# A change to a kernel

A Trainium2 kernel in raw Bass. Each change is traced through the code before it is run; then its result is given, and at the end why.

## The inputs

From the reference program:

~~~python
D_MODEL = 1024
BATCH = 1
SEQ = 512
DEPTH = 2
CHUNK = 64
Q_BLOCK = 128
DSA_Q_BLOCK = 64
ROPE_THETA = 10000.0
HEAD_DIM = 64
LN_EPS = 1e-5
DIFF_HEADS = 4
DIFF_V_DIM = 2 * HEAD_DIM
DSA_HEADS = 8
IDX_HEADS = 4
DSA_TOPK_MAX = 256
IDX_W_SCALE = (IDX_HEADS * HEAD_DIM) ** -0.5
FOX_HEADS = 8
N_BRANCH = 3
BRANCH_WIDTH = 512
N_EXPERTS = 32
N_GROUPS = 4
EXPERTS_PER_GROUP = N_EXPERTS // N_GROUPS
TOP_K = 2
D_EXPERT = 512
MOE_BLOCK = 128
DEEPNORM_ALPHA = (2 * DEPTH) ** 0.25
DEEPNORM_BETA = (8 * DEPTH) ** -0.25
DIFF_QK_WIDTH = DIFF_HEADS * 2 * HEAD_DIM
DIFF_V_WIDTH = DIFF_HEADS * DIFF_V_DIM
DSA_WIDTH = DSA_HEADS * HEAD_DIM
IDX_Q_WIDTH = IDX_HEADS * HEAD_DIM
FOX_WIDTH = FOX_HEADS * HEAD_DIM
IN_SPLITS = (DIFF_QK_WIDTH, DIFF_QK_WIDTH, DIFF_V_WIDTH,
             DSA_WIDTH, DSA_WIDTH, DSA_WIDTH,
             IDX_Q_WIDTH, HEAD_DIM, IDX_HEADS,
             FOX_WIDTH, FOX_WIDTH, FOX_WIDTH, FOX_HEADS,
             N_BRANCH * D_MODEL)
def setup_inputs(seed: int = 0) -> dict:
    key = jax.random.key(seed)
    ks = jax.random.split(key, 20)
    def nrm(k, shape, scale):
        return jax.random.normal(k, shape, jnp.float32) * scale
    x = nrm(ks[0], (BATCH, SEQ, D_MODEL), 1.0)
    offset = jax.random.randint(ks[1], (BATCH, 1), 0, SEQ, dtype=jnp.int32)
    positions = offset + jnp.arange(SEQ, dtype=jnp.int32)[None, :]
    return {
        'x': x,
        'positions': positions,
        'ln_in_g': 1.0 + nrm(ks[2], (D_MODEL,), 0.02),
        'ln_in_b': nrm(ks[3], (D_MODEL,), 0.02),
        'w_in': nrm(ks[4], (DEPTH, D_MODEL, IN_WIDTH), D_MODEL ** -0.5),
        'b_forget': 3.0 + nrm(ks[5], (DEPTH, FOX_HEADS), 0.5),
        'diff_lam': nrm(ks[6], (DEPTH, 4, HEAD_DIM), 0.1),
        'diff_norm_g': 1.0 + nrm(ks[7], (DEPTH, DIFF_V_DIM), 0.02),
        'w_br': nrm(ks[8], (DEPTH, N_BRANCH, BRANCH_WIDTH, D_MODEL),
                    BRANCH_WIDTH ** -0.5 * DEEPNORM_BETA),
        'w_o': nrm(ks[9], (DEPTH, D_MODEL, D_MODEL), D_MODEL ** -0.5 * DEEPNORM_BETA),
        'ln1_g': 1.0 + nrm(ks[10], (DEPTH, D_MODEL), 0.02),
        'ln1_b': nrm(ks[11], (DEPTH, D_MODEL), 0.02),
        'w_router': nrm(ks[12], (D_MODEL, N_EXPERTS), D_MODEL ** -0.5),
        'b_router': nrm(ks[13], (N_EXPERTS,), 0.01),
        'w_gate': nrm(ks[14], (DEPTH, N_EXPERTS, D_MODEL, D_EXPERT), D_MODEL ** -0.5),
        'w_up': nrm(ks[15], (DEPTH, N_EXPERTS, D_MODEL, D_EXPERT), D_MODEL ** -0.5),
        'w_down': nrm(ks[16], (DEPTH, N_EXPERTS, D_EXPERT, D_MODEL),
                      D_EXPERT ** -0.5 * DEEPNORM_BETA),
        'ln2_g': 1.0 + nrm(ks[17], (DEPTH, D_MODEL), 0.02),
        'ln2_b': nrm(ks[18], (DEPTH, D_MODEL), 0.02),
    }
def setup_inputs(seed=0):
    import zlib
    import numpy as np
    out = dict(_drawn_inputs(seed))
    spreads = {}
    factors = {'diff_norm_g': 3.552}
    for name, (base, spread) in spreads.items():
        noise = np.random.default_rng([zlib.crc32(name.encode()), seed]).standard_normal(out[name].shape)
        drawn = base * np.exp(spread * noise) if base else spread * noise
        out[name] = __import__('jax').numpy.asarray(drawn.astype(out[name].dtype))
    for name, factor in factors.items():
        out[name] = (out[name] * factor).astype(out[name].dtype)
    return out
~~~

## The kernel

This version passes the check below. Parts that the changes do not touch are left out, as marked.

~~~python
import math
from contextlib import ExitStack
import numpy as np
import concourse.bass as bass
from concourse import mybir
ALU = mybir.AluOpType
ACT = mybir.ActivationFunctionType
AX = mybir.AxisListType
F32 = mybir.dt.float32
BF16 = mybir.dt.bfloat16
I32 = mybir.dt.int32
F32R = mybir.dt.float32r
U32 = mybir.dt.uint32
P = 128
T = 512
NT = T // P
D = 1024
KD = D // P
# ... lines 19 to 27 left out
NEXP = 32
# ... lines 29 to 32 left out
BW = 512
KB = BW // P
# ... lines 35 to 38 left out
BRANCHES = ("f", "d", "s")
WBR = dict(d=0, s=1, f=2)
PAIRS = 4
NSTEP = PAIRS * NT
Q_ORDER = (0, 3, 1, 2)
CAP = 64
NOV = (2 * T - 1) // CAP
OVQ = (T - 1) // CAP
NBLK = NEXP + NOV
EPT = 8
NTURN = NEXP // EPT
RING = 4
MRING = 3
XRING = RING + 4
PIECE = 4096
# ... lines 54 to 60 left out
    def __init__(self, book, name, sem, turns=NTURN):
        self.book, self.sem, self.turns = book, sem, turns
# ... lines 63 to 66 left out
    def tick(self, key=None, by=1):
        s = self.book.scope
        self.n[s] += by
        if key is not None:
            self.marks[key] = (s, self.n[s])
        return by
# ... lines 73 to 86 left out
    def at(self, key, l=0, i=NTURN - 1):
        s, n = self.marks.get(key, ("pre", 0))
        return self.value(s, n, l, i)
# ... lines 90 to 104 left out
        self.read = read
def trunk(nc, book, ins, out):
# ... lines 107 to 109 left out
    C = CAP
    h_rows = nc.dram_tensor("h_rows", [T, D], F32).ap()
    y_halves = nc.dram_tensor("y_halves", [2 * T * 2, D // 2], F32).ap()
    with ExitStack() as ctx:
        def sb(name, shape, dt=F32):
            return ctx.enter_context(nc.sbuf_tensor(name, shape, dt))
        def signal(name, turns=NTURN):
            return Signal(book, name, ctx.enter_context(nc.semaphore(name)), turns)
        ps = ctx.enter_context(nc.psum_tensor("ps", [P, 8, 512], F32))
        bank = [Bank(book, b, ps[:, b, :], ctx.enter_context(nc.semaphore(f"bank{b}_full")),
                     ctx.enter_context(nc.semaphore(f"bank{b}_read"))) for b in range(8)]
        h = sb("h", [P, NT, D])
        with nc.sbuf_tensor("xslot", [P, 2, PIECE], F32) as xslot:
            pass
        hT_hi, hT_lo = sb("hT_hi", [P, KD, T], F32R), sb("hT_lo", [P, KD, T], F32R)
        with nc.sbuf_tensor("wslot", [P, PIECE], F32) as wslot:
            pass
        w_hi, w_lo = sb("w_hi", [P, 2, UNIT], F32R), sb("w_lo", [P, 2, UNIT], F32R)
# ... lines 128 to 134 left out
        c0 = P + C + NEXP
        half_less = cf[:, c0 + 3:c0 + 4]
        place = cf[:, c0 + 4:c0 + 4 + 2 * NT].rearrange("p (k t) -> p k t", k=2)
        inv_freq, sign_half, m_half = cf[:, c0:c0 + 1], cf[:, c0 + 1:c0 + 2], cf[:, c0 + 2:c0 + 3]
# ... lines 139 to 141 left out
        WRW = KD * NEXP + P - NEXP
        wr_hi, wr_lo = sb("wr_hi", [P, WRW], F32R), sb("wr_lo", [P, WRW], F32R)
        br = sb("br", [P, NEXP])
        b_f = sb("b_f", [P, 1])
        lamw = sb("lamw", [P, 8])
        laminit = sb("laminit", [P, 2])
        norm_g = sb("norm_g", [P, P])
        iw = sb("iw", [P, NT, IDX_H])
        small = sb("small", [P, 36])
# ... lines 151 to 156 stand in the diff
        v = scr[:, 4096:6144].rearrange("p (b t) -> p b t", t=T)
        yT = scr[:, 6144:10240].rearrange("p (b t) -> p b t", t=T)
        iqT = scr[:, 6144:7168].rearrange("p (b t) -> p b t", t=T)
        ikT = scr[:, 7168:7680]
        oT = scr[:, 10240:12288].rearrange("p (b t) -> p b t", t=T)
        pbuf = scr[:, 12288:14336].rearrange("p (n j k) -> p n j k", n=2, j=2)
        z = [scr[:, 12288:12800], scr[:, 12800:13312]]
# ... lines 164 to 170 stand in the diff
        ffx, ffe = scr[0:8, 15360:15872], scr[0:8, 15872:16384]
        lamv = scr[:, 7680:7936].rearrange("p (a d) -> p a d", d=HD)
        score3 = sb("score3", [P, T])
        score = {1: scr[:, 7936:8192], 2: scr[:, 9216:9600], 3: score3[:, :]}
        cT, c_rest = scr[0:8, 10240:10752], scr[0:8, 10752:11264]
        c_part = scr[0:8, 11264:11520].bitcast(BF16)
        c_parts = scr[0:CROWS, 9728:9984].bitcast(BF16)
# ... lines 178 to 183 stand in the diff
        got = [[scr[:, 6144 + (2 * t + k) * 1024:6144 + (2 * t + k + 1) * 1024] for k in range(2)] for t in range(NT)]
        xT = [scr[:, 10240 + n * KD * C:10240 + (n + 1) * KD * C].rearrange("p (k c) -> p k c", c=C) for n in range(2)]
        act_g = [scr[C:2 * C, 11264 + n * DE:11264 + (n + 1) * DE] for n in range(2)]
        hid = [scr[C:2 * C, 12288 + n * DE:12288 + (n + 1) * DE] for n in range(2)]
        hidT = [scr[:, 13312 + n * FE * C:13312 + (n + 1) * FE * C].rearrange("p (k c) -> p k c", c=C) for n in range(2)]
        RT = 14336
# ... lines 190 to 233 left out
        idle = ctx.enter_context(nc.semaphore("idle"))
# ... lines 235 to 258 left out
        lam_prod = signal("lam_prod")
        lam_exp = signal("lam_exp")
        cum_ready = signal("cum_ready")
        keep_ready = signal("keep_ready")
        max_ready = signal("max_ready")
        p_ready = signal("p_ready")
        ssq_ready = signal("ssq_ready")
# ... lines 266 to 271 stand in the diff
        rows_written = signal("rows_written")
        xin_land = [signal(f"xin_land{n}") for n in range(2)]
        y_stored = [signal(f"y_stored{n}") for n in range(2)]
        ysb_free = [signal(f"ysb_free{n}") for n in range(2)]
        got_land = [signal(f"got_land{t}") for t in range(NT)]
        got_used = signal("got_used")
# ... lines 278 to 293 left out
        pieces = ["idx"]
        for b in BRANCHES:
            pieces += [b + "q", b + "k", b + "v", b + "g0", b + "g1", b + "br"]
        pieces += ["wo0", "wo1"]
        in_slot = {name: n % MRING for n, name in enumerate(pieces)}
        slots = [ring[:, s, :] for s in range(RING)]
        slots += [xslot[:, 0, :], xslot[:, 1, :], scr[:, 0:PIECE], wslot[:, :]]
        def cols(slot, k0=KD):
# ... lines 302 to 311 stand in the diff
                return w[:, 2 * q:2 * q + 2, :]
            return w[:, :, q * P:(q + 1) * P]
        def unit_part(part, name, q):
            k, c = raw_unit(name, q).shape[1:]
            return part[:, unit_no[name, q] % 2, 0:k * c].rearrange("p (k c) -> p k c", c=c)
        def unit_end(name, q):
            if name == "idx":
# ... lines 319 to 324 stand in the diff
        def wait_unit_used(eng, name, q, l):
            key = unit_end(name, q)
            if key is None:
                eng.wait_ge(unit_used.sem, unit_used.at((name, q), l))
            else:
# ... lines 330 to 337 stand in the diff
            return (5, 7)[n % 2] if br == "d" else 7
        def pt_bank(br, j):
            return 4 if br == "d" else 4 + j
        def width(t):
            return (t + 1) * P
        def tile_of(n):
            return Q_ORDER[n % NT]
        def tok(t):
            return slice(t * P, (t + 1) * P)
        with nc.Block() as block:
# ... lines 348 to 375 left out
            def _(sp):
# ... lines 377 to 389 left out
                with sp.Fori(0, DEPTH) as l:
                    book.scope = "layer"
                    one = bass.ds(l, 1)
                    def multiplied(key, i=NTURN - 1):
                        b = book.where.get(key, 0)
                        sp.wait_ge(bank[b].full.sem, bank[b].full.at(key, l, i))
                        alone(sp)
                    def released(name):
                        if name in last_reader:
                            multiplied(last_reader[name])
# ... lines 400 to 402 left out
                    for n, name in enumerate(pieces):
                        s = in_slot[name]
# ... lines 405 to 414 left out
                        if n >= MRING:
                            released(pieces[n - MRING])
# ... lines 417 to 423 left out
                        elif name[1:] == "br":
                            parts = [(w_br[one, WBR[name[0]]].rearrange("o (k p) c -> p (o k) c", p=P), cols(s, KB))]
                        elif name[:2] == "wo":
                            r0 = int(name[2]) * BW
                            parts = [(w_o[one, r0:r0 + BW, :].rearrange("o (k p) c -> p (o k) c", p=P), cols(s, KB))]
                        else:
                            c = COL[name] if name in COL else COL["g"] + WBR[name[0]] * D + int(name[2]) * BW
                            parts = [(w_in[one, :, c:c + BW].rearrange("o (k p) c -> p (o k) c", p=P), cols(s))]
# ... lines 432 to 434 left out
                        s, m = expert_slot(n // 3, n % 3), n % 3
                        src = (w_gate, w_up, w_down)[m][one, e].rearrange("o q p c -> p (o q c)")
                        sp.dma_start(slots[s], src).then_inc(land[s].sem, land[s].tick(key, 16))
                    def used(n, i=NTURN - 1):
                        multiplied(("y", n // 3) if n % 3 == 2 else ("gu", n // 3), i)
                    for n in range(XRING):
# ... lines 441 to 447 stand in the diff
                            sp.wait_ge(y_ready.sem, y_ready.at("y", l))
                            alone(sp)
                        else:
                            multiplied("router")
                        expert_piece(n, ("first", n), slice(n // 3, n // 3 + 1))
                    with sp.Fori(0, NTURN - 1) as i:
# ... lines 454 to 459 left out
                    for n in range(3 * EPT - XRING):
# ... lines 461 to 463 left out
                        expert_piece(after, None, slice(e, e + 1))
                    multiplied(("y", EPT - 1))
# ... lines 466 to 469 left out
            def _(pe):
                mm = nc.tensor.matmul
                turn = {"pj": 0}
                def free(b, l=0, i=0):
                    pe.wait_ge(bank[b].read, bank[b].full.now(l, i))
                def filled(ins, b, key):
                    book.where[key] = b
                    ins.then_inc(bank[b].full.sem, bank[b].full.tick(key))
                def in_sbuf(b, key, l=0, i=NTURN - 1):
                    pe.wait_ge(bank[b].read, bank[b].full.at(key, l, i))
                def transpose_tile(key, t, l=0):
                    pe.wait_ge(h_ready.sem, h_ready.at((key, t), l))
                    for half in range(2):
                        b = 2 * (t % 2) + half
                        free(b, l)
# ... lines 485 to 492 left out
                def split_product(out, a, b, first, last):
                    mm(out, a[0], b[1], start=first, stop=False)
                    mm(out, a[1], b[0], start=False, stop=False)
                    return mm(out, a[0], b[0], start=False, stop=last)
                def unit(name, q, l):
                    pe.wait_ge(lo_ready.sem, lo_ready.at((name, q), l))
                    parts = [unit_part(part, name, q) for part in (w_hi, w_lo)]
                    return lambda k, c=slice(None): [part[:, k, c] for part in parts]
                def hT(k, c=slice(None)):
                    return hT_hi[:, k, c], hT_lo[:, k, c]
                def project(key, l, name, q, b=None):
# ... lines 504 to 506 left out
                    w = unit(name, q, l)
                    free(b, l)
                    for k in range(KD):
                        ins = split_product(bank[b].t, w(k), hT(k), k == 0, k == KD - 1)
# ... lines 511 to 514 left out
                def landed(name, l):
                    s = in_slot[name]
                    pe.wait_ge(land[s].sem, land[s].at(name, l))
                def index_logits(l):
                    projected(["iq0", "iq1", "ik"], l, "idx")
                    w = unit("idx", 3, l)
                    b = turn["pj"] % 4
                    turn["pj"] += 1
                    free(b, l)
                    for k in range(KD):
                        ins = split_product(bank[b].t[0:IDX_W - 352, :], w(k), hT(k), k == 0, k == KD - 1)
                    filled(ins, b, "iwff")
                    pe.wait_ge(roped.sem, roped.at("ik", l))
                    for t in range(1, NT):
                        if t == 2:
                            pe.wait_ge(iwT_ready.sem, iwT_ready.at("iwT", l))
                            alone(pe)
                            free(6, l)
# ... lines 533 to 537 left out
                        for hd in range(IDX_H):
                            free(hd, l)
                            rows = slice(HD * (hd % 2), HD * (hd % 2) + HD)
                            ins = mm(bank[hd].t[:, 0:width(t)], iqT[rows, hd // 2, tok(t)],
# ... lines 542 to 544 left out
                def queries_keys_values(br, l):
                    for what in "qk":
                        name = br + what
                        projected([(name, n) for n in range(KB)], l, name)
                    name = br + "v"
                    first = turn["pj"]
                    turn["pj"] += NT
                    for q in range(4):
                        w = unit(name, q, l)
                        for t in range(NT):
                            b = (first + t) % 4
                            if q == 0:
                                free(b, l)
                            for k in range(2):
                                ins = split_product(bank[b].t, hT(2 * q + k, tok(t)), w(k), q + k == 0, q + k == 4)
# ... lines 560 to 563 left out
                def attention(br, l):
                    if br == "f":
                        pe.wait_ge(cum_ready.sem, cum_ready.at("cum", l))
                    else:
                        pe.wait_ge(roped.sem, roped.at((br + "k", KB - 1), l))
                    if br == "s":
                        pe.wait_ge(keep_ready.sem, keep_ready.at("keep", l))
                    for t in range(NT):
                        in_sbuf(book.where[(br + "v", t)], (br + "v", t), l)
                    def scores(n):
# ... lines 574 to 576 left out
                        for j in range(2):
                            free(2 * (n % 2) + j, l)
                        for j in range(2):
                            rows = slice(HD * j, HD * j + HD)
                            mm(bank[2 * (n % 2) + j].t[:, 0:W], qT[rows, p, tok(t)], kT[rows, p, 0:W], start=True,
                               stop=part and br != "f")
                        for j in range(2):
                            b = 2 * (n % 2) + j
                            o = bank[b].t
                            if br == "f":
                                mm(o[:, 0:W], pick[:, 2 * p + j:2 * p + j + 1].to_broadcast([CROWS, P]), c_parts[:, 0:W], start=False, stop=True)
                            if not part:
                                ins = mm(o[:, 0:W], identb, keep[:, (t - 1) * T:(t - 1) * T + W], start=False,
                                         stop=True)
                            else:
                                ins = mm(o[:, t * P:W], identb, causal_mask if br == "f" else chunk_mask,
                                         start=False, stop=True, skip_group_check=True)
                            filled(ins, b, ("score", br, n, j))
                    def turn_probs(n):
                        t = tile_of(n)
                        pe.wait_ge(p_ready.sem, p_ready.at((br, n), l))
                        for j in range(1 if br == "d" else 2):
                            b = pt_bank(br, j)
                            free(b, l)
# ... lines 601 to 604 left out
                    def gate_half(n):
                        c, part = divmod(n, 2)
                        w = unit(br + "g" + str(c // 4), c % 4, l)
                        if part == 0:
                            free(6, l)
                        for k in range(part * KD // 2, (part + 1) * KD // 2):
                            ins = split_product(bank[6].t, w(k), hT(k), k == 0, k == KD - 1)
                        if part:
                            filled(ins, 6, ("g", br, c))
                    def values(n):
                        p, t = n // NT, tile_of(n)
                        b = o_bank(br, n)
                        free(b, l)
                        if br == "d":
                            in_sbuf(pt_bank(br, 0), ("pt", br, n, 0), l)
                            for k in range(t + 1):
                                ins = mm(bank[b].t[:, 0:P], ptb[:, n % 2, k * P:(k + 1) * P], v[:, k, tok(p)],
                                         start=(k == 0), stop=(k == t))
                        else:
                            for j in range(2):
                                in_sbuf(4 + j, ("pt", br, n, j), l)
                            for k in range(t + 1):
                                for j in range(2):
                                    ins = mm(bank[b].t[j * HD:(j + 1) * HD, 0:P],
# ... lines 629 to 632 left out
                    def turn_normed(n):
                        b = o_bank(br, n)
                        free(b, l)
                        filled(nc.tensor.transpose(bank[b].t[:, 0:P], onorm[n % 2], ident), b, ("on", n))
                    for n in range(NSTEP + 4):
                        if n < NSTEP:
                            scores(n)
                        if 2 <= n < NSTEP + 2:
                            turn_probs(n - 2)
                        if n < NSTEP:
                            gate_half(n)
                        if 3 <= n < NSTEP + 3:
                            values(n - 3)
# ... lines 646 to 662 stand in the diff
                    landed("wo1", l)
                    for t in range(NT):
                        for half in range(2):
                            b = 4 + (2 * t + half) % 4
                            free(b, l)
                            for k in range(KD):
                                w = cols(in_slot["wo0" if k < KB else "wo1"], KB)
                                ins = mm(bank[b].t, yT[:, k, tok(t)], w[:, k % KB, half * 512:(half + 1) * 512],
                                         start=(k == 0), stop=(k == KD - 1))
# ... lines 672 to 675 left out
                def transposed(key, l):
                    for t in (NT - 2, NT - 1):
                        for half in range(2):
                            in_sbuf(2 * (t % 2) + half, (key, t, half), l)
                def route(l):
                    transposed("ln1", l)
                    free(4, l)
                    for k in range(KD):
                        ins = split_product(bank[4].t, [part[:, k * NEXP:k * NEXP + P] for part in (wr_hi, wr_lo)], hT(k),
                                            k == 0, k == KD - 1)
                    filled(ins, 4, "router")
                    in_sbuf(4, "router", l)
                    alone(pe)
                    free(6, l)
# ... lines 690 to 695 left out
                    free(5, l)
                    for t in range(NT + 1):
                        for u in range(min(t + 1, NT)):
                            ins = mm(bank[5].t[:, t * NEXP:(t + 1) * NEXP], tri if u == t else ones, both[:, u, :],
# ... lines 700 to 702 left out
                    free(5, l)
                    for k in range(2):
                        for t in range(NT):
                            for half in range(2):
                                ins = mm(bank[5].t[half * C:(half + 1) * C, 0:NBLK], row_hot[:, k, t, :],
                                         blk_val[:, k, t, :], start=(k + t == 0), stop=(k == 1 and t == NT - 1))
                    filled(ins, 5, "places")
                def turn_rows(n, b):
                    for k in range(KD):
# ... lines 712 to 714 left out
                def gate_up(n, slots, b):
                    wg, wu = cols(slots[0]), cols(slots[1])
                    for k in range(KD):
                        mm(bank[b].t[0:C, :], xT[n][:, k, :], wg[:, k, :], start=(k == 0), stop=(k == KD - 1))
                        ins = mm(bank[b].t[C:2 * C, :], xT[n][:, k, :], wu[:, k, :], start=(k == 0),
                                 stop=(k == KD - 1))
# ... lines 721 to 726 left out
                def down(n, s, b):
                    w = cols(s, FE)
                    for f in range(FE):
                        for half in range(2):
                            ins = mm(bank[b].t[half * C:(half + 1) * C, :], hidT[n][:, f, :],
                                     w[:, f, half * 512:(half + 1) * 512], start=(f == 0), stop=(f == FE - 1))
                    return ins
                def expert_rows(e, landed_at, l, i=0):
                    n = e % 2
                    pe.wait_ge(xin_land[n].sem, landed_at)
                    free(n, l, i)
                    alone(pe)
                    filled(turn_rows(n, n), n, ("x", e))
                def expert_turn(l, i):
                    def piece_landed(e, m):
                        s, n = expert_slot(e, m), 3 * e + m
                        pe.wait_ge(land[s].sem, land[s].at(("first", n % XRING), l) + i * land[s].total["pair"]
                                   + 16 * (n // XRING))
                        return s
                    for e in range(EPT):
                        n = e % 2
                        free(n, l, i)
                        slots = [piece_landed(e, m) for m in range(2)]
                        free(2 + 2 * n, l, i)
                        filled(gate_up(n, slots, 2 + 2 * n), 2 + 2 * n, ("gu", e))
                        expert_rows(e + 1, xin_land[(e + 1) % 2].start(l, i) + 16 * ((e + 1) // 2), l, i)
                        in_sbuf(2 + 2 * n, ("gu", e), l, i)
                        free(3 + 2 * n, l, i)
# ... lines 755 to 757 left out
                        free(6 + n, l, i)
                        in_sbuf(3 + 2 * n, ("ht", e), l, i)
# ... lines 760 to 782 left out
                with pe.Fori(0, DEPTH) as l:
# ... lines 784 to 787 left out
                    for br_ in BRANCHES:
                        queries_keys_values(br_, l)
                        attention(br_, l)
                        gated_output(br_, l)
# ... lines 792 to 804 left out
            def _(act):
                rope_n = [0]
                split = [0]
                def filled(b, key, l=0, i=NTURN - 1):
                    act.wait_ge(bank[b].full.sem, bank[b].full.at(key, l, i))
                def in_sbuf(b, key, l=0, i=NTURN - 1):
                    act.wait_ge(bank[b].read, bank[b].full.at(key, l, i))
                def copy(dst, b, src, scale=1.0):
                    nc.scalar.activation(dst, src, ACT.Copy, scale=scale).then_inc(bank[b].read, 1)
                def take_hT(key, l=0):
                    for t in range(NT):
                        for half in range(2):
                            b = 2 * (t % 2) + half
                            filled(b, (key, t, half), l)
                            nc.scalar.activation(hT_hi[:, 4 * half:4 * half + 4, tok(t)], bank[b].t.rearrange(
                                "p (k c) -> p k c", c=P), ACT.Copy).then_inc(hT_hi_ready.sem,
                                                                            hT_hi_ready.tick((key, t, half)))
                def split_to(last, l):
                    while split[0] <= unit_no[last]:
                        name, q = units[split[0]]
                        s = in_slot[name]
                        act.wait_ge(land[s].sem, land[s].at(name, l))
                        if split[0] >= 2:
                            wait_unit_used(act, *units[split[0] - 2], l)
                        nc.scalar.activation(unit_part(w_hi, name, q), raw_unit(name, q), ACT.Copy).then_inc(
                            hi_ready.sem, hi_ready.tick((name, q)))
                        split[0] += 1
                def take_z(key, l, scale=1.0, after=None):
# ... lines 833 to 839 left out
                    in_sbuf(b, key, l)
# ... lines 841 to 844 left out
                def take_projections(br, l):
                    if br != "f":
                        for c in (KD - 2, KD - 1):
                            before = BRANCHES[BRANCHES.index(br) - 1]
                            in_sbuf(c % 4, ("br", before, c), l)
                    for what in "qk":
                        for n in range(KB):
                            key = (br + what, n)
                            split_to(units[unit_no[key] + 1], l)
                            sc = SCALE if what == "q" else 1.0
                            if br == "f":
                                b = book.where.get(key, 0)
                                filled(b, key, l)
                                copy((qT if what == "q" else kT)[:, n, :], b, bank[b].t, sc)
                            else:
                                take_z(key, l, sc)
                    split_to((br + "v", 3), l)
# ... lines 862 to 865 left out
                    split_to((br + "g0", 1), l)
                def attention(br, l):
                    first = unit_no[br + "g0", 0]
                    for n in range(NSTEP + 4):
                        if n < NSTEP:
# ... lines 871 to 880 left out
                        if 2 <= n < NSTEP + 2:
# ... lines 882 to 884 left out
                            if m >= 2:
                                filled(o_bank(br, m - 2), ("o", br, m - 2), l)
                            copy(ptb[:, m % 2, 0:width(tile_of(m))], b, bank[b].t[:, 0:width(tile_of(m))])
                        if n < NSTEP and n % 2:
                            filled(6, ("g", br, n // 2), l)
                            copy(gate[:, n // 2, :], 6, bank[6].t)
                        if 3 <= n < NSTEP + 3:
                            m = n - 3
                            b = o_bank(br, m)
# ... lines 894 to 896 left out
                                                     accum_out=ssq[m % 2]).then_inc(ssq_ready.sem, ssq_ready.tick(m))
                            else:
                                copy(oT[:, m // NT, tok(tile_of(m))], b, bank[b].t[:, 0:P])
                        if br == "d" and n >= 4:
                            m = n - 4
                            b = o_bank(br, m)
# ... lines 903 to 918 stand in the diff
                nc.scalar.activation(cos, z[1], ACT.Sin).then_inc(act_seq.sem, act_seq.tick("trig"))
                take_hT("ln0")
                act.wait_ge(const_land.sem, const_land.at("all"))
                nc.scalar.activation(wr_hi[:, 0:KD * NEXP], wr, ACT.Copy).then_inc(wr_hi_ready.sem, wr_hi_ready.tick("wr"))
                count_blocks(act)
                with act.Fori(0, DEPTH) as l:
# ... lines 925 to 929 left out
                    for n, key in enumerate(("iq0", "iq1", "ik")):
                        split_to(("idx", n + 1), l)
                        take_z(key, l)
                    split_to(("fq", 1), l)
# ... lines 934 to 948 left out
                    for br_ in BRANCHES:
                        take_projections(br_, l)
                        attention(br_, l)
                        gates(br_, l)
# ... lines 953 to 957 left out
                    nc.scalar.activation(h[:, :, :], h[:, :, :], ACT.Copy, scale=ALPHA).then_inc(
# ... lines 959 to 986 left out
            def _(dve):
# ... lines 988 to 992 left out
                def filled(b, key, l=0, i=NTURN - 1):
                    dve.wait_ge(bank[b].full.sem, bank[b].full.at(key, l, i))
                def in_sbuf(b, key, l=0, i=NTURN - 1):
                    dve.wait_ge(bank[b].read, bank[b].full.at(key, l, i))
                def split_to(last, l):
                    while split[0] <= unit_no[last]:
                        name, q = units[split[0]]
                        dve.wait_ge(hi_ready.sem, hi_ready.at((name, q), l))
                        V.tensor_tensor(unit_part(w_lo, name, q), raw_unit(name, q),
                                        unit_part(w_hi, name, q).bitcast(F32), ALU.subtract).then_inc(
                            lo_ready.sem, lo_ready.tick((name, q)))
                        split[0] += 1
                def take_hT(key, t, l):
                    for half in range(2):
                        b = 2 * (t % 2) + half
                        dst = slice(4 * half, 4 * half + 4), tok(t)
                        dve.wait_ge(hT_hi_ready.sem, hT_hi_ready.at((key, t, half), l))
                        V.tensor_tensor(hT_lo[:, dst[0], dst[1]], bank[b].t.rearrange("p (k c) -> p k c", c=P),
                                        hT_hi[:, dst[0], dst[1]].bitcast(F32), ALU.subtract).then_inc(bank[b].read, 1)
                def layer_norm(key, l, source):
# ... lines 1013 to 1021 left out
                    def normalise(t):
# ... lines 1023 to 1025 left out
                        link(V.scalar_tensor_tensor(h[:, t, :], h[:, t, :], moments[:, t, 0:1], ln_g,
                                                    ALU.subtract, ALU.mult), l)
# ... lines 1028 to 1037 left out
                def rope(r, key, src_key, dst, l):
                    zb = book.where.get(src_key, 0)
                    in_sbuf(zb, src_key, l)
# ... lines 1041 to 1046 left out
                def index_scores(l):
                    m = 0
                    for t in range(1, NT):
                        W = width(t)
                        for hd in range(IDX_H):
                            in_sbuf(hd, ("logit", t, hd), l)
# ... lines 1053 to 1061 left out
                def forget_sums(l):
                    in_sbuf(book.where.get("iwff", 0), "iwff", l)
# ... lines 1064 to 1066 left out
                    link(V.scalar_tensor_tensor(ffx, ffx, 0.0, ffe, ALU.min, ALU.subtract), l)
                    link(V.memset(c_parts, 0.0), l)
                    link(V.tensor_tensor_scan(cT, zeros[0:8, 0:1].to_broadcast([8, T]), ffx, 0.0, ALU.add, ALU.add), l)
                    rest = cT
                    for part in range(3):
                        link(V.tensor_copy(c_part, rest), l)
                        if part < 2:
                            link(V.tensor_tensor(c_rest, rest, c_part, ALU.subtract), l)
# ... lines 1075 to 1078 left out
                def pick_keys(l, n, last):
                    for m in range(n, last):
                        t, r = 1 + m // (TOPK // 8), m % (TOPK // 8)
                        alone(dve)
                        link(V.max(top8, score[t]), l)
                        alone(dve)
                        link(V.match_replace(score[t], top8, score[t], TAKEN), l)
                        if r == TOPK // 8 - 1:
                            V.tensor_scalar(keep[:, (t - 1) * T:(t - 1) * T + width(t)], score[t], 0.5 * TAKEN, NEG,
                                            ALU.is_gt, ALU.mult).then_inc(keep_ready.sem, keep_ready.tick("keep"))
                def lambdas(l):
                    dve.wait_ge(lam_exp.sem, lam_exp.at("lam", l))
                    link(V.tensor_tensor(lamw[:, 6:7], lamw[:, 5:6], lamw[:, 4:5], ALU.subtract), l)
                    V.tensor_tensor(neg_lam, lamw[:, 6:7], laminit[:, 0:1], ALU.subtract).then_inc(
                        dve_seq.sem, dve_seq.tick())
                    link(V.tensor_scalar(norm_g[:, :], norm_g[:, :], laminit[:, 1:2], None, ALU.mult), l)
                def attention(br, l):
                    first = unit_no[br + "g0", 0]
# ... lines 1097 to 1103 left out
                    def normalise(n):
# ... lines 1105 to 1108 left out
                        in_sbuf(b, ("score", br, n, 0), l)
                        in_sbuf(b + 1, ("score", br, n, 1), l)
# ... lines 1111 to 1120 left out
                    def take_probs(n):
                        W = width(tile_of(n))
                        filled(5, ("pt", br, n, 1), l)
                        if n >= 2:
                            filled(o_bank(br, n - 2), ("o", br, n - 2), l)
                        V.tensor_copy(ptb[:, n % 2, 512:512 + W], bank[5].t[:, 0:W]).then_inc(bank[5].read, 1)
                    def head_norm(n):
                        b = o_bank(br, n)
# ... lines 1129 to 1132 left out
                    for n in range(NSTEP + 3):
                        if n < NSTEP:
                            row_max(n)
                        if 1 <= n < NSTEP + 1:
                            normalise(n - 1)
                        if br != "d" and 2 <= n < NSTEP + 2:
                            take_probs(n - 2)
# ... lines 1140 to 1152 stand in the diff
                        V.tensor_tensor(dst, gate[:, c, :], bank[b].t, ALU.mult).then_inc(bank[b].read, 1)
                        in_sbuf(b, ("br", br, c), l)
                        if br != BRANCHES[0]:
# ... lines 1156 to 1163 stand in the diff
                            b = 4 + (2 * t + half) % 4
                            filled(b, ("m", t, half), l)
                            hh = h[:, t, half * 512:(half + 1) * 512]
                            V.scalar_tensor_tensor(hh, hh, ALPHA, bank[b].t, ALU.mult, ALU.add).then_inc(
                                bank[b].read, 1)
                            in_sbuf(b, ("m", t, half), l)
                    return source
                def route(l):
# ... lines 1172 to 1177 left out
                    in_sbuf(6, "aff", l)
# ... lines 1179 to 1223 left out
                    in_sbuf(5, "rank", l)
                    L(V.tensor_scalar(ovc, ovc, MAGIC, None, ALU.add))
                    N(V.tensor_scalar(ovc, ovc, MAGIC, 0.0, ALU.subtract, ALU.max))
# ... lines 1227 to 1229 left out
                    N(V.tensor_scalar(quo, quo, MAGIC, None, ALU.subtract))
                    L(V.tensor_tensor_scan(cum, zeros[:, 0:NEXP], ovc, 0.0, ALU.add, ALU.add))
                    L(V.tensor_tensor(base, cum, ovc, ALU.subtract))
# ... lines 1233 to 1236 left out
                    L(V.tensor_tensor(r8a, r8a, eidf, ALU.subtract))
# ... lines 1238 to 1261 left out
                def indices(l):
# ... lines 1263 to 1265 left out
                    link(V.tensor_scalar(second, at, 2.0 * T + 0.5, -float(T), ALU.is_gt, ALU.mult), l)
# ... lines 1267 to 1270 left out
                    in_sbuf(5, "places", l)
# ... lines 1272 to 1291 left out
                link(V.tensor_scalar(r2, r2, MAGIC, None, ALU.subtract))
# ... lines 1293 to 1304 left out
                V.tensor_tensor(wr_lo[:, 0:KD * NEXP], wr, wr_hi[:, 0:KD * NEXP].bitcast(F32), ALU.subtract).then_inc(
                    wr_ready.sem, wr_ready.tick("wr"))
                for part in (wr_hi, wr_lo):
                    V.memset(part[:, KD * NEXP:WRW].bitcast(F32), 0.0).then_inc(wr_ready.sem, wr_ready.tick("wr"))
# ... lines 1309 to 1312 left out
                with dve.Fori(0, DEPTH) as l:
                    book.scope = "layer"
                    split[0] = 0
                    for r, (key, dst) in enumerate((("iq0", iqT[:, 0, :]), ("iq1", iqT[:, 1, :]), ("ik", ikT))):
                        split_to(units[r + 2], l)
                        rope(r, key, key, dst, l)
                    split_to(("fq", 1), l)
# ... lines 1320 to 1329 left out
                    in_sbuf(6, "iw", l)
                    index_scores(l)
                    dve.wait_ge(small_land.sem, small_land.at("all", l))
                    pairs = lamv[:, :, :].rearrange("p (a b) d -> p a b d", b=2)
                    link(V.tensor_tensor(pairs[:, :, 0, :], pairs[:, :, 0, :], pairs[:, :, 1, :], ALU.mult), l)
                    V.tensor_reduce(lamw[:, 2:4], pairs[:, :, 0, :], AX.X, ALU.add).then_inc(
                        lam_prod.sem, lam_prod.tick("lam"))
# ... lines 1337 to 1343 stand in the diff
                        if br_ != "f":
                            for what, dst in (("q", qT), ("k", kT)):
                                for n in range(KB):
# ... lines 1347 to 1352 stand in the diff
                    layer_norm("ln1", l, mixer_rows(l))
                    route(l)
                    indices(l)
                    schedule(l)
                    def rows(e, i=0):
                        n = e % 2
# ... lines 1359 to 1396 left out
            def _(pool):
# ... lines 1398 to 1420 left out
                def gather_rows(n, sig, key=None, idx=None):
                    pool.indirect_dma_start(
                        out=xin[n], out_offset=None, in_=h_rows,
                        in_offset=bass.IndirectOffsetOnAxis(ap=x_now[n] if idx is None else idx, axis=0),
                        bounds_check=T - 1, oob_is_err=False).then_inc(sig.sem, sig.tick(key, 16))
                def scatter_rows(n, sig, key=None):
                    pool.indirect_dma_start(
                        out=y_halves, out_offset=bass.IndirectOffsetOnAxis(ap=y_now[n], axis=0),
                        in_=ysb[n], in_offset=None,
                        bounds_check=4 * T - 1, oob_is_err=False).then_inc(sig.sem, sig.tick(key, 16))
# ... lines 1431 to 1440 left out
                with pool.Fori(0, DEPTH) as l:
                    book.scope = "layer"
                    for n in range(NSTEP):
# ... lines 1444 to 1451 left out
                    for n in (NSTEP - 2, NSTEP - 1):
                        b = o_bank("s", n)
# ... lines 1454 to 1548 left out
def kernel(**inputs):
# ... lines 1550 to 1555 left out
    while True:
# ... lines 1557 to 1559 left out
        out = nc.dram_tensor("out", (1, T, D), F32, kind="ExternalOutput").ap()
# ... lines 1561 to 1565 left out
~~~

## The check

Each version is built for the chip and then run in the instruction-level simulator with its race detector on. The run must end, and the outputs must be finite and agree with the reference within bounds. A version can fail by a data race, a semaphore race, a deadlock, NaN or inf, wrong values, a read of memory that it has not written, or a refusal by the build. The simulator fills memory that was never written with NaN and refuses most reads of bytes that still belong to an earlier tile. The race detector takes semaphore waits and drains, with what follows from them, as order. Queue order serves between TensorE's matmuls and transposes, except in the row-tile case below; on another engine it does not order a compute instruction's write after an earlier compute instruction's read, whatever the distance. It also counts as data races, when nothing orders them, two engines on one PSUM bank and 32-partition quadrant, reads included; two matmuls from different row tiles of one tiling mode into one bank and quadrant; and two Pool instructions in which different Q7 cores both read or both write the same 16 partitions, the cores being counted from each operand's start partition. A wait on an engine's compute instruction covers its earlier compute instructions. Most reads of SBUF or PSUM bytes last written under another tensor's name are refused, padding included.

## Change 1, to the kernel above

~~~diff
--- before.py
+++ after.py
@@ -151,6 +151,10 @@
         stats = sb("stats", [P, NT, 2, 6])
         moments = sb("moments", [P, NT, 2])
         rstd = sb("rstd", [P, NT])
+        with ExitStack() as under:
+            under.enter_context(nc.sbuf_tensor("under_o", [P, 12288], F32))
+            o_hi = under.enter_context(nc.sbuf_tensor("o_hi", [P, KB, T], F32R))
+            o_lo = under.enter_context(nc.sbuf_tensor("o_lo", [P, KB, T], F32R))
         scr = sb("scr", [P, 18176])
         qT = scr[:, 0:2048].rearrange("p (b t) -> p b t", t=T)
         kT = scr[:, 2048:4096].rearrange("p (b t) -> p b t", t=T)
@@ -164,7 +168,6 @@
         r1, r2 = scr[:, 13312:13824], scr[:, 13824:14336]
         z_turned = [scr[:, 14336:14848], scr[:, 14848:15360]]
         gate = ring[:, MRING, :].rearrange("p (c t) -> p c t", t=T)
-        prod = scr[:, 13312:13824]
         ptb = scr[:, 14336:16384].rearrange("p (n w) -> p n w", n=2)
         wr = scr[:, 14336:14336 + KD * NEXP]
         relu = [scr[:, 14336:14848], scr[:, 14848:15360]]
@@ -178,6 +181,7 @@
         keep = scr[:, 16384:17152].bitcast(BF16)
         cos, sin = scr[:, 17152:17664], scr[:, 17664:18176]
         onorm = [score3[:, 0:P], score3[:, P:2 * P]]
+        prod = score3[:, :]
         ln_g, ln_b = scr[:, 4096:5120], scr[:, 5120:6144]
         xin = [scr[0:C, 7424:8448], scr[0:C, 8448:9472]]
         ysb = [scr[:, 9472:9984], scr[:, 16640:17152]]
@@ -266,6 +270,8 @@
         rms_ready = signal("rms_ready")
         y_ready = signal("y_ready")
         gate_ready = signal("gate_ready")
+        o_hi_ready = signal("o_hi_ready")
+        o_lo_ready = signal("o_lo_ready")
         aff_ready = signal("aff_ready")
         hot_ready = signal("hot_ready")
         index_ready = signal("index_ready")
@@ -302,10 +308,12 @@
             return slots[slot].rearrange("p (k c) -> p k c", k=k0)
         IDX_W, IWT, FFT = 424, 32, 64
         idx_cols = ring[:, in_slot["idx"], 0:KD * IDX_W].rearrange("p (k c) -> p k c", c=IDX_W)
-        units = [(name, q) for name in pieces if name[1:] != "br" and name[:2] != "wo" for q in range(4)]
+        units = [(name, q) for name in pieces if name[:2] != "wo" for q in range(4)]
         unit_no = {unit: n for n, unit in enumerate(units)}
         def raw_unit(name, q):
             w = cols(in_slot[name])
+            if name[1:] == "br":
+                return cols(in_slot[name], KB)[:, :, q * 2 * P:(q + 1) * 2 * P]
             if name == "idx":
                 return idx_cols[:, :, q * P:(q + 1) * P] if q < 3 else idx_cols[:, :, 352:IDX_W]
             if name[1:] == "v":
@@ -319,6 +327,8 @@
                 return ("iq0", "iq1", "ik", "iwff")[q]
             if name[1:] == "v" and q < 3:
                 return None
+            if name[1:] == "br":
+                return ("br", name[0], 2 * q + 1)
             if name[1] == "g":
                 return ("g", name[0], 4 * int(name[2]) + q)
             return (name, q)
@@ -330,8 +340,6 @@
                 b = book.where.get(key, 0)
                 eng.wait_ge(bank[b].full.sem, bank[b].full.at(key, l))
         last_reader = {"wo0": ("m", NT - 1, 1), "wo1": ("m", NT - 1, 1)}
-        for b in BRANCHES:
-            last_reader[b + "br"] = ("br", b, KD - 1)
         def expert_slot(e, m):
             return (6, 7, 0, MRING, 1, 2, 4, 5)[(3 * e + m) % XRING]
         def o_bank(br, n):
@@ -441,7 +449,7 @@
                         if n == 0:
                             multiplied(("o", "s", NSTEP - 1))
                         elif n == 1:
-                            multiplied(("g", "s", KD - 1))
+                            multiplied(("br", "s", KD - 1))
                         elif expert_slot(n // 3, n % 3) < MRING:
                             released([p_ for p_ in pieces if in_slot[p_] == expert_slot(n // 3, n % 3)][-1])
                         elif expert_slot(n // 3, n % 3) == MRING:
@@ -646,17 +654,18 @@
                         if br == "d" and n >= 4:
                             turn_normed(n - 4)
                 def gated_output(br, l):
-                    for n in ((NSTEP - 2, NSTEP - 1) if br == "d" else (NSTEP - 1,)):
-                        b = o_bank(br, n)
-                        in_sbuf(b, ("on", n) if br == "d" else ("o", br, n), l)
-                    landed(br + "br", l)
-                    wb = cols(in_slot[br + "br"], KB)
-                    for c in range(KD):
-                        free(c % 4, l)
+                    for c0 in range(0, KD, 2):
+                        w = unit(br + "br", c0 // 2, l)
+                        for c in (c0, c0 + 1):
+                            free(c % 4, l)
                         for k in range(KB):
-                            ins = mm(bank[c % 4].t, wb[:, k, c * P:(c + 1) * P], oT[:, k, :], start=(k == 0),
-                                     stop=(k == KB - 1))
-                        filled(ins, c % 4, ("br", br, c))
+                            if c0 == 0:
+                                pe.wait_ge(o_lo_ready.sem, o_lo_ready.at((br, k), l))
+                            for c in (c0, c0 + 1):
+                                ins = split_product(bank[c % 4].t, w(k, slice((c - c0) * P, (c - c0 + 1) * P)),
+                                                    (o_hi[:, k, :], o_lo[:, k, :]), k == 0, k == KB - 1)
+                                if k == KB - 1:
+                                    filled(ins, c % 4, ("br", br, c))
                 def output(l):
                     pe.wait_ge(y_ready.sem, y_ready.at("y", l))
                     landed("wo0", l)
@@ -903,16 +912,22 @@
                             filled(b, ("on", m), l)
                             copy(oT[:, m // NT, tok(tile_of(m))], b, bank[b].t[:, 0:P])
                         if n < NSTEP and n % 2:
-                            split_to(units[first + min(n // 2 + 2, KD - 1)], l)
+                            split_to(units[first + n // 2 + 2], l)
                 def gates(br, l):
                     first = unit_no[br + "g0", 0]
+                    for k in range(KB):
+                        in_sbuf(o_bank(br, NT * k + NT - 1), ("on", NT * k + NT - 1) if br == "d" else
+                                ("o", br, NT * k + NT - 1), l)
+                        nc.scalar.activation(o_hi[:, k, :], oT[:, k, :], ACT.Copy).then_inc(
+                            o_hi_ready.sem, o_hi_ready.tick((br, k)))
+                    split_to(units[first + KD + 1], l)
                     in_sbuf(6, ("g", br, KD - 1), l)
                     alone(act)
                     for c in range(KD):
                         nc.scalar.activation(gate[:, c, :], gate[:, c, :], ACT.Sigmoid).then_inc(
                             gate_ready.sem, gate_ready.tick((br, c)))
-                        if c in (1, 3):
-                            split_to(units[min(first + KD + c // 2, len(units) - 1)], l)
+                        if c in (2, 4, 6, 7):
+                            split_to(units[min(first + KD + {2: 2, 4: 3, 6: 4, 7: 5}[c], len(units) - 1)], l)
                 book.scope = "pre"
                 act.wait_ge(angle_ready.sem, angle_ready.at("angles"))
                 nc.scalar.activation(sin, z[0], ACT.Sin).then_inc(act_seq.sem, act_seq.tick())
@@ -1140,13 +1155,18 @@
                         if br == "d" and n >= 3:
                             head_norm(n - 3)
                         if 2 <= n < NSTEP and n % 2 == 0:
-                            split_to(units[first + min(n // 2 + 1, KD - 1)], l)
+                            split_to(units[first + n // 2 + 1], l)
                 def gated_sum(br, l):
+                    for k in range(KB):
+                        dve.wait_ge(o_hi_ready.sem, o_hi_ready.at((br, k), l))
+                        V.tensor_tensor(o_lo[:, k, :], oT[:, k, :], o_hi[:, k, :].bitcast(F32), ALU.subtract).then_inc(
+                            o_lo_ready.sem, o_lo_ready.tick((br, k)))
+                    split_to(units[unit_no[br + "br", 1]], l)
                     first = unit_no[br + "g0", 0]
                     for c in range(KD):
                         b = c % 4
                         if br == "f":
-                            pick_keys(l, 32 + 2 * c, 34 + 2 * c)
+                            pick_keys(l, 24 + 2 * min(c, 4), 24 + 2 * min(c + 1, 4))
                         dve.wait_ge(gate_ready.sem, gate_ready.at((br, c), l))
                         filled(b, ("br", br, c), l)
                         dst = yT[:, c, :] if br == BRANCHES[0] else prod
@@ -1156,8 +1176,8 @@
                             V.tensor_tensor(yT[:, c, :], yT[:, c, :], prod, ALU.add).then_inc(
                                 y_ready.sem, y_ready.tick("y"))
                             dve.wait_ge(y_ready.sem, y_ready.now(l))
-                        if c in (2, 4):
-                            split_to(units[min(first + KD + c // 2 - 1, len(units) - 1)], l)
+                        if c in (1, 3, 5, 7):
+                            split_to(units[min(first + KD + 2 + c // 2, len(units) - 1)], l)
                 def mixer_rows(l):
                     def source(t):
                         for half in range(2):
@@ -1337,7 +1357,7 @@
                     forget_sums(l)
                     lambdas(l)
                     for m in range(12):
-                        pick_keys(l, 8 * m // 3, 8 * (m + 1) // 3)
+                        pick_keys(l, 2 * m, 2 * m + 2)
                         split_to(units[unit_no["fq", 2] + m], l)
                     r = 3
                     for br_ in BRANCHES:
@@ -1347,6 +1367,9 @@
                                     split_to(units[unit_no[br_ + what, n] + 2], l)
                                     rope(r, (br_ + what, n), (br_ + what, n), dst[:, n, :], l)
                                     r += 1
+                                    if br_ == "d":
+                                        m = 32 + 2 * (KB * (what == "k") + n)
+                                        pick_keys(l, m, m + 2)
                             split_to((br_ + "g0", 1), l)
                         attention(br_, l)
                         gated_sum(br_, l)
~~~

### Trace

1. Hunks in order.
 - `under_o` (12288 words), `o_hi`, `o_lo` (2048 words each, F32R) are entered, then released, before `scr`.
 - `prod` moves from `scr[:, 13312:13824]` to `score3`.
 - Signals `o_hi_ready` and `o_lo_ready` are added.
 - `units` gains four `br` units per branch; `raw_unit` and `unit_end` gain `br` cases; `last_reader` loses `br`.
 - SP piece n==1 waits for `("br","s",7)`.
 - `gated_output` becomes a three-product split over column pairs.
 - ACT `attention`/`gates` and DVE `attention`/`gated_sum` get new split points; ACT writes `o_hi`, DVE writes `o_lo`.
 - `pick_keys` is rescheduled.

2. Aliasing. The released stack gives `scr` the start of `under_o`, so `o_hi` is scr words 12288–14335 (`pbuf`) and `o_lo` is 14336–16383 (`ptb`). The end, 16384, is below 18176, so no space is added, and `keep` (16384 up) is untouched. Each is written in full and read under its own name. Do later scr reads there meet bytes under the `o_hi` name? `z`, `r1`, `pbuf`, `ptb` and `z_turned` are temporaries of a projection or attention phase that the older attention code already overwrote, so nothing persistent lives there. Some of their write lines are left out.

3. First write of `o_hi` against readers of `pbuf`. ACT reaches `gates` after its whole attention loop, which includes copying `("o", br, 15)` or, for d, `("on", 15)`. PE filled those after the last `turn_probs(15)`, both j. The Trainium skill's TensorE page says matmuls complete in program order, so every transpose out of `pbuf` has finished. PE had waited on `p_ready` for the writes. Closed by `filled(o_bank...)` and PE order.

4. `o_lo` over `ptb`. DVE waits `o_hi_ready.at((br, k))`, which follows ACT's passage of `("o", br, 15)`; `values(15)` is the last reader of `ptb`. Ordered.

5. Is `oT` complete for block k? `in_sbuf(o_bank(br, 4k+3), ...)` waits for the read count of n=4k+3; ACT's earlier copies are covered by its later one. For d, n=4k+2 uses bank 5 and n=4k+3 bank 7, and the copies are both on ACT in order. PE lost its own `in_sbuf` waits on `oT`, but reads only `o_hi`/`o_lo` and waits `o_lo_ready` for each k at c0=0. DVE's lo follows ACT's hi, so one wait covers both.

6. Next writers of the `o_hi`/`o_lo` bytes. ACT's `take_projections` begins with `in_sbuf(c % 4, ("br", before, c))` for c=6,7, so PE has finished before `z` is written. DVE has itself waited `filled(b, ("br", br, 7))` before `rope` writes r1/r2. Later f attention in the next layer is far behind.

7. Unit shapes. A `br` unit is [P, 4, 256] = 1024 words, the size of an 8×128 unit. `w(k, slice(0,128))` and `slice(128,256)` give 128×128 stationary operands; moving is 128×512, one bank. Four units cover 1024 columns, c = 2q and 2q+1. Both groups of a pair are open at once, in banks c%4 and c%4+1, so neither `start` clears the other.

8. Deadlock, first trips, with F = `first`. ACT n=1 splits F+2; n=13 splits F+8, waiting for unit F+6, i.e. `("g", br, 6)`, just copied. n=15 splits F+9, waiting for `("g", br, 7)`, also just taken. DVE at n=14 splits F+8, whose hi comes at ACT n=13; ACT there needs maxima up to 13, already issued. `br` lands after `released(br+"v")`, long satisfied.

9. Deadlock in the gates. DVE makes `o_lo` 0–3, then splits F+9. PE runs c0=0 and c0=2 on banks 0–3. ACT after c=2 splits F+10, waiting `("br",1)`: PE c0=0 needs only F+8 and `o_lo`. DVE after c=1 splits F+10. ACT after c=4 splits F+11, waiting `("br",3)`. DVE after c=3 splits F+11. PE c0=4 needs banks 0,1 read (DVE c=0,1) and F+10: available. ACT after c=6 splits F+12, waiting `("br",5)`; after c=7 F+13, waiting `("br",7)`, which needs DVE c=2,3 and F+11. DVE after c=5 and 7 splits F+12 and F+13, whose gates 6 and 7 are not held by it. The next branch's q piece replaces g0, already split. No cycle; branch s clamps at F+11.

10. Ring and wslot reuse. Without `last_reader`, `released(br)` takes the other arm, on omitted lines 400–402; it already serves the other split pieces. Slot 7 (`wslot`) aliases `w_hi`/`w_lo`, whose last user is now PE's `("br","s",7)`, exactly the new wait.

11. `pick_keys`. The old total was 32+16=48 over three tiles, so 16 per tile. New: 12×2 gives 0–23; f c=0..3 gives 24–31, then empty ranges; d's eight ropes give 32–47. All 48 occur once, and the last `keep_ready` tick precedes s attention on DVE. `link` and `alone` stand around each pick as before.

12. Does `yT` destroy scores? Score 2 is scr 9216–9599, in `yT` c=6 (9216–9727), and its last pick is at c=3. That final `tensor_scalar` is not linked, and DVE queue order does not order a write after a read. But `in_sbuf(b, ("br", br, 3), l)` makes DVE wait on its later product, which covers it. Score 1 (c=3) ended at m=15.

13. `score3` now holds score 3, then `onorm`, then `prod`. d's `onorm` writes come after the last pick: DVE's probabilities feed PE, whose `("o", d, n)` is needed by the norm, so the chain passes back through DVE (the `head_norm` body is left out). `prod` overwrites `onorm` after `filled(("br", d, c))`, behind PE's `turn_normed`. In d and s each `prod` read is followed by the `y_ready.now` wait before the next write. f writes `yT` directly, so score 3 survives f.

14. Legality. ACT writes F32R SBUF to SBUF; DVE's two inputs both start at partition 0. The split product adds terms to the former single one, so values should come closer to the reference.

15. Weighing. The riskiest access is `o_hi` over `pbuf`, closed by ACT's earlier waits on `("o"/"on", br, 15)` and PE order. Next is the unlinked read of score 2, closed by `in_sbuf(("br", br, 3))`. The residue is in omitted lines. The forecast is that it passes.

Verdict before the run: it passes the check (chance of passing: 85 in 100).

### Result

The version passed the check. It also gave the right result on a Trainium2 chip.

## Why change 1 passed

A near version read memory that it had not written, or went out of bounds:

~~~text
RuntimeError: Attempt to read data for sbuf tensor w_hi (id: 11) accessed memory that's potentially conflicting with
  - wslot (line 125, 
~~~

From that version to this one:

~~~diff
--- before.py
+++ after.py
@@ -450,5 +450,5 @@
                             multiplied(("o", "s", NSTEP - 1))
                         elif n == 1:
-                            multiplied(("g", "s", KD - 1))
+                            multiplied(("br", "s", KD - 1))
                         elif expert_slot(n // 3, n % 3) < MRING:
                             released([p_ for p_ in pieces if in_slot[p_] == expert_slot(n // 3, n % 3)][-1])
~~~

The place that could most easily break is the expert prefetch into `slots[7]`. That slot is `wslot[:, :]`, and `wslot` is released just before `w_hi, w_lo` are entered, so it shares their bytes. `expert_slot` gives expert piece n = 1 slot 7.

Before change 1 the last units held in `w_hi` and `w_lo` were the s gates, because `units` excluded the `br` pieces and `gated_output` read the raw ring. `multiplied(("g", "s", KD - 1))` was therefore enough. Now `units` ends with `("sbr", 0)` to `("sbr", 3)`, which are split into these bytes and multiplied after the gates.

The line `multiplied(("br", "s", KD - 1))` waits for the last of those products. TensorE matmuls complete in program order (Trainium skill, TensorE page), so earlier readers are covered as well. Each unit reaches PE through `lo_ready`, which puts the ACT and DVE accesses before the products.

The near version differs only in that line. Its message names a `w_hi` read meeting bytes of `wslot`, which fits the expert DMA landing while s `br` units were still needed. The reader is not named; it is likely the PE product or the DVE subtraction. The rule, from the check and the message, is that most reads of bytes last written under another name are refused.

The trace in hindsight. Step 10 decided it: slot 7 aliases `w_hi`/`w_lo`, and the new wait names their last user. Step 15 nevertheless ranked `o_hi` over `pbuf` as riskiest.

Step 3 is false for d in "both j": `range(1 if br == "d" else 2)` gives one `j`; its order still holds. Step 6 passes over writers after s: `hid` and `hidT` lie in the words of `o_hi`, and the experts of the same layer use them before the next layer's f.

Step 14's "adds terms to the former single one, so values should come closer" does not follow: the former `mm` took unsplit operands, while `split_product` omits low times low.

Steps 2, 8, 10, 11 and 13 leaned partly on left-out lines: temporary writes, ACT's maxima waits, `released`, `TOPK`, and `head_norm`. The pass settles these doubts for the simulator, and the chip run gave the right result.

To carry over. When a change adds later users of a buffer whose bytes are also a prefetch slot under another name, check that the prefetch waits for the new last reader rather than the old one.
